# A change to a kernel

A Trainium2 kernel in Tile. Each change is traced through the code before it is run; then its result is given, and at the end why.

## The inputs

From the reference program:

~~~python
D_MODEL = 1024
BATCH = 1
SEQ = 128
DEPTH = 2
DEC_BATCH = 1
DEC_SEQ = 512
PAST_LEN = 128
GRID_W = 64
CHUNK = 128
Q_BLOCK = 128
A_WIDTH = D_MODEL // 2
A_GROUPS = 4
A_GC = A_WIDTH // A_GROUPS
HEAD_DIM = 64
N_Q = (D_MODEL // 2) // HEAD_DIM
N_KV = N_Q // 4
GQA = N_Q // N_KV
Q_W = N_Q * HEAD_DIM
KV_W = N_KV * HEAD_DIM
ROPE_THETA = 10000.0
C_HEAD = 64
C_WIDTH = D_MODEL // 2
C_HEADS = C_WIDTH // C_HEAD
DECAY_LORA = 64
AAA_LORA = 64
GATE_LORA = 128
N_DIR = 2
RWKV_FEAT = 3 * C_WIDTH + DECAY_LORA + AAA_LORA
GN_EPS = 64e-5
N_BRANCH = 3
D_FF = 4 * D_MODEL
ALPHA = (2 * DEPTH) ** 0.25
BETA = (8 * DEPTH) ** -0.25
IN_SIZES = (A_WIDTH, A_WIDTH, Q_W, KV_W, KV_W, 3 * C_WIDTH, N_DIR * (DECAY_LORA + AAA_LORA), GATE_LORA, N_BRANCH * D_MODEL)
IN_COLS = A_WIDTH * 2 + Q_W + 2 * KV_W + 3 * C_WIDTH + N_DIR * (DECAY_LORA + AAA_LORA) + GATE_LORA + N_BRANCH * D_MODEL
kernel_name = 'hybrid_diffusion_gmlp_gqa_rwkv7_step'
_first_inputs = setup_inputs
~~~

The reference program's inputs, by name, type and shape:

~~~text
x_prompt: float32 [1, 128, 1024]
x_sample: float32 [1, 512, 1024]
cache_k: float32 [1, 2, 128, 2, 64]
cache_v: float32 [1, 2, 128, 2, 64]
state_wkv: float32 [1, 2, 2, 8, 64, 64]
c: float32 [1, 1024]
c_ctx: float32 [1024]
w_ada: float32 [2, 1024, 6144]
b_ada: float32 [2, 6144]
w_in: float32 [2, 1024, 6784]
sgu_ln_g: float32 [2, 512]
sgu_ln_b: float32 [2, 512]
sgu_w: float32 [2, 4, 128, 128]
sgu_b: float32 [2, 4, 128]
q_norm: float32 [2, 64]
k_norm: float32 [2, 64]
rwkv_mu: float32 [2, 2, 1664]
rwkv_w0: float32 [2, 2, 512]
rwkv_w2: float32 [2, 2, 64, 512]
rwkv_a0: float32 [2, 2, 512]
rwkv_a2: float32 [2, 2, 64, 512]
rwkv_k_k: float32 [2, 512]
rwkv_k_a: float32 [2, 512]
rwkv_r_k: float32 [2, 8, 64]
rwkv_g2: float32 [2, 128, 512]
rwkv_lnx_g: float32 [2, 512]
rwkv_lnx_b: float32 [2, 512]
w_branch: float32 [2, 3, 512, 1024]
w_out: float32 [2, 1024, 1024]
ln1_g: float32 [2, 1024]
ln1_b: float32 [2, 1024]
w_up: float32 [2, 1024, 4096]
w_down: float32 [2, 4096, 1024]
ln2_g: float32 [2, 1024]
ln2_b: float32 [2, 1024]
~~~

## The kernel

This version passes the check below. Parts that the changes do not touch are left out, as marked.

~~~python
import math
from contextlib import ExitStack
from itertools import chain, islice
import numpy as np
import concourse.bass as bass
import concourse.tile as tile
from concourse import mybir
from concourse._compat import with_exitstack
F32 = mybir.dt.float32
F32R = mybir.dt.float32r
AF = mybir.ActivationFunctionType
ALU = mybir.AluOpType
AX = mybir.AxisListType
D = 1024
DEPTH = 2
NP, NS = 128, 512
NTOK = NP + NS
NT = NTOK // 128
HALF = NTOK // 2
KT = D // 128
ALPHA = (2 * DEPTH) ** 0.25
KAPPA = 0.5 * math.exp(-0.5)
NCH = NTOK // 64
NI = 2 * NCH
CG = 11
POOLT = (3,)
PRO = (1, 0, 1)
ORDER = ((0, 1), (1, 1), (0, 1), (-1, 1), (-1, 1), (0, 1), (1, 1))
GORD = (((0, 4), (4, 4), (8, 2)), ((8, 2), (4, 4), (0, 4)))
HORD = (((8, 2), (4, 4), (0, 4)), ((0, 4), (4, 4), (8, 2)))
WORD = (((8, 2), (0, 8)), ((0, 8), (8, 2)))
LASTP = (0, 1, 2)
DVEK, PREX = (5, 5), True
EARLY = 2
ADAR, FIRST = (12, 3), 5
RS, AFW = (), 512
FILL, FILLA, NG, CUT = 1, 4, 24, 256
K13 = ["e0", "e1", "e2", "e3", "e4", "w", "w", "Ld", "ec", "bon", "bon", "Y0", "Y1"]
RAWB, WB = 3, 3
class Two(list):
    cut = HALF
    def of(self, h, x):
        return x[:, self.cut:NTOK] if h else x[:, 0:self.cut]
    def at(self, h):
        return self[h][:, 0:NTOK - self.cut if h else self.cut]
class Net:
    def __init__(self, ctx, tc, a, outs, depth):
        self.tc, self.nc, self.a, self.outs, self.depth = tc, tc.nc, a, outs, depth
        P = lambda **k: ctx.enter_context(tc.tile_pool(**k))
# ... lines 50 to 52 left out
        self.w = P(name="w", bufs=2)
        self.big = P(name="big", bufs=2)
        self.kp = P(name="kp", bufs=1)
        self.sm = P(name="sm", bufs=2)
        self.dram = P(name="dram", bufs=1, space=bass.MemoryType.DRAM)
# ... lines 58 to 63 left out
    def nm(self, s):
        self.n += 1
        return f"{s}{self.n}"
    def K(self, tag, dt=F32, n=640):
        return self.kp.tile([128, n], dt, tag=tag, name=self.nm(tag), bufs=2 if tag in ("w", "bon", "f", "P", "Q") else 1,
                            padded_shape=[128, 650])
    def even16(self):
        k = [self.K(t, F32R) for t in K13]
        r = self.rav([128, 3, NTOK], F32R)
        return k[:9] + [r[:, 0], r[:, 1], r[:, 2]] + k[9:]
    def odd16(self):
        slots = [self.L([128, 6, NTOK], F32R), self.L([128, 6, NTOK], F32R), self.rav([128, 3, NTOK], F32R)]
        return [s[:, i, :] for s in slots for i in range(s.shape[1])] + [self.big1("R1", [128, NTOK], F32R)]
    def rav(self, shape, dt=F32):
        return self.big.tile(shape, dt, tag="RAV", name=self.nm("RAV"))
    def A(self, s="pa", which=None):
        if which is None:
            self.turn = which = 1 - self.turn
        return Two([self.bank(2 * which + h, s) for h in range(2)])
    def bank(self, i, s):
        return self.psA.tile([128, 512], F32, tag=f"A{i}", name=self.nm(s))
    def D(self, s="pd"):
        return self.psD.tile([128, 512], F32, tag="D", name=self.nm(s))
    def Sp(self, s="ps"):
        return self.psS.tile([128, 512], F32, tag="S", name=self.nm(s))
    def B(self, s="pb"):
        return self.psB.tile([128, 512], F32, tag="B", name=self.nm(s))
    def S(self, shape, s="s", dt=F32, bufs=None):
        return self.sm.tile(shape, dt, tag=s, name=self.nm(s), **({"bufs": bufs} if bufs else {}))
    def L(self, shape, dt=F32):
        return self.big.tile(shape, dt, tag="L", name=self.nm("L"), padded_shape=None)
    def big1(self, tag, shape, dt=F32):
        return self.big.tile(shape, dt, tag=tag, name=self.nm(tag), bufs=1)
    def load(self, out, in_):
        self.nc.sync.dma_start(out=out, in_=in_)
    def wsplit(self, src, extra=False):
        return [self.whalf(src[:, 512 * i:512 * i + 512], extra) for i in range(2)]
    def whalf(self, src, extra=False):
        nc = self.nc
        raw = self.w.tile([128, 512], F32, tag="raw", name=self.nm("raw"), bufs=RAWB)
# ... lines 104 to 108 left out
        else:
            hi = self.w.tile([128, 512], F32R, tag="hi", name=self.nm("hi"), bufs=WB)
            lo = self.w.tile([128, 512], F32R, tag="lo", name=self.nm("lo"), bufs=WB)
        self.split(raw, hi, lo)
        return hi, lo
    def mm_k(self, ps, w, k, x):
        c = slice(128 * (k % 4), 128 * (k % 4) + 128)
        for h in range(2):
            for p, (w_, x_) in enumerate(((w[0], x[0]), (w[0], x[1]), (w[1], x[0]))):
                self.nc.tensor.matmul(ps[h][:, 0:HALF], w_[:, c], x_[:, HALF * h:HALF * h + HALF],
                                      start=(k == 0 and p == 0), stop=(k == KT - 1 and p == 2))
    def mm_fm(self, ps, wb, xs, halves=(0, 1)):
        nc = self.nc
        n = len(xs)
        for h in halves:
            for k, (xh, xl) in enumerate(xs):
                hi, lo = wb[k // 4]
                c = slice(128 * (k % 4), 128 * (k % 4) + 128)
                for p, (w, x) in enumerate(((hi, xh), (hi, xl), (lo, xh))):
                    nc.tensor.matmul(ps.at(h), w[:, c], ps.of(h, x), start=(k == 0 and p == 0), stop=(k == n - 1 and p == 2))
# ... lines 129 to 150 left out
    def tm_out(self):
        a, b = self.A("tm"), self.five("tm")
        return [a[t % 2][:, 256 * (t // 2):256 * (t // 2) + 256] for t in range(4)] + [b[:, 0:256]]
    def wtm(self, src):
        return [b for kh in range(2) for b in self.wsplit(src[kh].rearrange("p k c -> p (k c)"))]
    def mm_tm(self, out, wbs, xs):
        nc = self.nc
        n = len(xs)
        for k, t in [(k, t) for k in range(n) for t in range(NT)]:
            xh, xl = xs[k]
            hi, lo = wbs[k // 2]
            c = slice(256 * (k % 2), 256 * (k % 2) + 256)
            ts = slice(128 * t, 128 * t + 128)
            alone = t == 4
            for p, (x, w) in enumerate(((xh, hi), (xh, lo), (xl, hi))):
                nc.tensor.matmul(out[t], x[:, ts], w[:, c], start=(k == 0 and p == 0 and (alone or t < 2)),
                                 stop=(k == n - 1 and p == 2 and (alone or t > 1)))
    def tm_last(self, srcs, xs, slots):
# ... lines 169 to 180 left out
        for t in range(NT):
            ts = slice(128 * t, 128 * t + 128)
            for cb in range(2):
                o = out[t][:, 256 * cb:256 * cb + 256]
                for k in range(n):
# ... lines 186 to 188 left out
                    for p, (x, w) in enumerate(((xh, hi), (xh, lo), (xl, hi))):
                        nc.tensor.matmul(o, x[:, ts], w[:, c], start=(k == 0 and p == 0), stop=(k == n - 1 and p == 2))
            yield t, out[t]
    def ev(self, ps, t):
        return [(ps.of(h, t), ps.at(h)) for h in range(2)]
    def split(self, x, hi, lo):
        self.nc.scalar.activation(hi, x, AF.Copy)
        self.nc.vector.tensor_sub(lo, x, hi.bitcast(F32))
    def consts(self):
        nc, a = self.nc, self.a
        c = self.c = {}
        cT = self.const.tile([128, KT, 2], F32, name="cT")
        self.load(cT, a["cT"])
        sg = self.const.tile([128, KT, 2], F32, name="c_sg")
# ... lines 203 to 209 left out
        c["neghalf"] = self.const.tile([128, 16], F32, name="neghalf")
        nc.gpsimd.memset(c["neghalf"], -0.5)
    def consts2(self, names):
        nc, a, c = self.nc, self.a, self.c
        for name in names:
            narrow = name in ("maskf", "maskr", "E")
            t = self.K("f") if narrow else self.const.tile(list(a[name].shape), F32, name=f"c_{name}")
            if narrow:
                n = math.prod(a[name].shape[1:])
                t = t[0:a[name].shape[0], 0:n]
                self.load(t, a[name].rearrange("p a b -> p (a b)") if name == "E" else a[name])
                c[name] = self.const.tile(list(a[name].shape), mybir.dt.bfloat16, name=f"c_{name}")
                nc.gpsimd.tensor_copy(c[name].rearrange("p a b -> p (a b)") if name == "E" else c[name], t)
            else:
                self.load(t, a[name])
                c[name] = t
        if "ident" in names:
            c["one"] = self.const.tile([128, 64], F32, name="one")
            nc.gpsimd.memset(c["one"], 1.0)
            c["neg"] = self.const.tile([128, 128], F32R, name="neg")
            nc.vector.tensor_scalar(c["neg"], c["ident"], 0.0, -1.0, ALU.mult, ALU.add)
            c["wl"] = self.const.tile([128, 2, 128], F32R, name="wl")
            for i in range(2):
                nc.gpsimd.memset(c["wl"].bitcast(F32)[64 - 64 * i:128 - 64 * i, i], 0.0)
        if "E" in names:
            c["scanf"] = self.const.tile([128, NTOK], mybir.dt.bfloat16, name="scanf")
            nc.gpsimd.memset(c["scanf"], 1.0)
            nc.gpsimd.memset(c["scanf"][:, ::64], 0.0)
    def rstd(self, out, var, eps, n, scale=1.0):
        nc = self.nc
        (nc.vector if n in RS else nc.gpsimd).tensor_scalar(out, var, scale, eps, ALU.mult, ALU.add)
        nc.gpsimd.tensor_tensor(out=out, in0=out, in1=self.c["neghalf"][:, 0:n], op=ALU.pow)
    def ada_block(self, l, cb, acc, ws, tmp=None):
        nc, a, cs = self.nc, self.a, self.c["silu"]
        for k in range(KT):
            if k:
# ... lines 246 to 259 left out
        ps = self.D("ada")
# ... lines 261 to 272 left out
    def layer_params(self, l):
# ... lines 274 to 276 left out
        def new(shape, s):
            return self.lay.tile(shape, F32, tag=s, name=self.nm(s))
# ... lines 279 to 290 left out
        for src, dst, m, b in (("w0", "w0h", 0.5, 0.0), ("a0", "a0h", 0.5, 0.0), ("k_k", "nkk", -1.0, 0.0),
                               ("k_k", "hkk", 0.5, 0.0), ("k_a", "hka", 0.5, 0.0), ("k_a", "oka", -0.5, 1.0)):
            c[dst] = new([128, c[src].shape[1]], dst)
            nc.gpsimd.tensor_scalar(c[dst], c[src], m, b, ALU.mult, ALU.add)
    def scale_bias(self, l, sh, sc, g=None, b=None):
        nc, c = self.nc, self.lc[l]
        scale, bias = self.S([128, KT, 2], "hsc", bufs=2), self.S([128, KT, 2], "hbi", bufs=2)
        nc.vector.tensor_scalar(scale, c[f"mod{sc}"], 1.0, None, ALU.add)
        if True:
            gb = lambda t: t.unsqueeze(2).to_broadcast([128, KT, 2])
            nc.vector.tensor_tensor(out=bias, in0=scale, in1=gb(b), op=ALU.mult)
            nc.vector.tensor_add(bias, bias, c[f"mod{sh}"])
            nc.vector.tensor_tensor(out=scale, in0=scale, in1=gb(g), op=ALU.mult)
        return scale, bias
    def h4(self):
        return self.hp_.tile([128, 4, NTOK], F32R, tag="h", name=self.nm("h"))
    def new_hT(self):
        g = [(self.h4(), self.h4()) for _ in range(2)]
        return g, [(g[k // 4][0][:, k % 4, :], g[k // 4][1][:, k % 4, :]) for k in range(KT)]
# ... lines 310 to 332 left out
        cs = [self.K("P"), self.K("P")]
# ... lines 334 to 387 left out
    def attn_core(self, l):
# ... lines 389 to 391 left out
        def bank():
            turn[0] ^= 1
            return self.bank(2 + turn[0], "at")
        for g in range(2):
            kk = self.big1("F6", [128, 2, 768], F32R)
            kh, kl = kk[:, 0], kk[:, 1]
            V = self.big1("V", [128, 6, 64])
# ... lines 399 to 416 left out
            for t in range(NT):
# ... lines 418 to 449 left out
                for k in range(nk):
# ... lines 451 to 456 left out
                    PT = self.K("Q")[:, 0:512] if k else den
# ... lines 458 to 465 left out
                    nc.tensor.matmul(o[64 * h:64 * h + 64, 256:512], c["one"], d4[:, h], start=True, stop=True)
# ... lines 467 to 513 left out
    def ln_stats(self, x, nch, eps):
        nc = self.nc
        st = self.S([128, 2, 6], "bn")
        n = x.shape[1] // nch
        for i in range(nch):
            nc.vector.bn_stats(st[:, i, :], x[:, n * i:n * i + n])
        mv = self.S([128, 2], "mv")
        nc.vector.bn_aggr(mv, st[:, 0:nch, :].rearrange("p a b -> p (a b)"))
        rs, nm = self.S([128, 1], "rsd"), self.S([128, 1], "nmr")
        self.rstd(rs, mv[:, 1:2], eps, 1)
        nc.vector.scalar_tensor_tensor(nm, mv[:, 0:1], -1.0, rs, ALU.mult, ALU.mult)
        return rs, nm
    def pad_evac(self, raw, ps):
        nc = self.nc
        nc.gpsimd.memset(raw[:, 0:1], 0.0)
        nc.gpsimd.memset(raw[:, 129:130], 0.0)
        nc.gpsimd.memset(raw[:, 642:643], 0.0)
        nc.scalar.activation(raw[:, 1:129], ps[0][:, 0:128], AF.Copy)
        nc.scalar.activation(raw[:, 130:2 + ps.cut], ps[0][:, 128:ps.cut], AF.Copy)
        nc.scalar.activation(raw[:, 2 + ps.cut:642], ps.at(1), AF.Copy)
    def shift(self, d, raw, mu, omu, dst):
        nc = self.nc
        for s0, n0, n1 in ((1, 0, 128), (130, 128, 640)):
            n = n1 - n0
            o = dst(n0, n1)
            nb = s0 + (1 if d else -1)
            v = (lambda ap: ap.rearrange("p (c t) -> p c t", t=64)) if len(o.shape) == 3 else (lambda ap: ap)
            nc.scalar.activation(o, v(raw[:, s0:s0 + n]), AF.Copy, scale=omu)
            nc.vector.scalar_tensor_tensor(o, v(raw[:, nb:nb + n]), mu, o, ALU.mult, ALU.add)
    def rwkv_proj(self, l, hT, tiles, pre=()):
        nc, a, c, lc = self.nc, self.a, self.c, self.lc[l]
        outs = self.fm_blocks([a["win_f"][l, i].rearrange("p k c -> p (k c)") for i in tiles], hT, tiles[0] == 0 and not pre, pre)
        for i, ps in zip(tiles, outs):
# ... lines 547 to 582 left out
    def head_pair(self, l, hp):
        nc, a, lc = self.nc, self.a, self.lc[l]
        s = {}
        s["bon"] = self.K("bon")
        s["Y"] = {}
        self.hs[hp] = s
        return s
# ... lines 590 to 623 left out
    def unit(self, l, hp, d):
# ... lines 625 to 633 left out
        raw = self.K("w", n=643)
        self.load(raw, self.rk[l][3 + 3 * hp + 0])
        self.shift(d, raw, col(mu, m(0)), col(omu, m(0)), lambda n0, n1: r[:, n0:n1])
        raw = self.K("w", n=643)
# ... lines 638 to 672 left out
        one, last = (0, 64) if d == 0 else (64, 0)
        nc.gpsimd.memset(ec[:, :, one:one + 1], 1.0)
        nc.scalar.activation(ec[:, :, own], ch(cw), AF.Exp, scale=-KAPPA)
        edge = self.S([128, NCH], "edge", bufs=2)
        nc.gpsimd.tensor_copy(edge, ec[:, :, last])
        nc.scalar.activation(cw, cw, AF.Exp, scale=KAPPA)
        yield
        RAV = self.rav([128, NCH, 3, 64])
        BK = self.big.tile([128, NCH, 2, 64], F32, tag="BK", name=self.nm("BK"), bufs=1)
        raw = self.K("w", n=643)
# ... lines 683 to 693 left out
        nc.vector.tensor_tensor(out=Kv, in0=ch(ta), in1=ch(cw), op=ALU.mult)
        nc.scalar.activation(k, k, AF.Square, scale=col(lc["k_k"], hp))
        ss = self.K("e4")[0:2, 0:640]
        s4 = ss.rearrange("h (f c t) -> h c f t", f=2, t=32)
        ps = self.B("ss")
        for h in range(2):
            nc.tensor.matmul(ps[64 * h:64 * h + 2, 0:HALF], c["blk1"][:, 129:131], k[:, HALF * h:HALF * h + HALF], start=True, stop=True)
        for h in range(2):
            nc.scalar.activation(s4[:, 5 * h:5 * h + 5], ps[64 * h:64 * h + 2, 0:HALF].rearrange("p (c f t) -> p c f t", f=2, t=32), AF.Copy)
        ssd = self.dram.tile([2, NCH, 2, 32], F32, name=self.nm("ssd"))
        self.load(ssd.rearrange("f c h t -> h (f c) t"), ss.rearrange("h (g t) -> h g t", t=32))
        nc.vector.scalar_tensor_tensor(r, r, col(lc["r_k"], hp), ta, ALU.mult, ALU.mult)
        rb = r if d else bon
        rb3 = ch(rb)
        for h in range(2):
            ps = self.B("bo")
            nc.tensor.matmul(ps[:, 0:HALF], c["blk1"][:, 0:128], r[:, HALF * h:HALF * h + HALF], start=True, stop=True)
            s0 = slice(5 * h, 5 * h + 5)
            nc.vector.tensor_tensor(out=rb3[:, s0, :], in0=ps[:, 0:HALF].rearrange("p (c t) -> p c t", t=64), in1=Vv[:, s0, :], op=ALU.mult)
        if d:
            nc.gpsimd.tensor_tensor(out=bon, in0=bon, in1=r, op=ALU.add)
        yield
        G = self.units["G", d] = self.units.get(("G", d)) or self.L([128, NCH, 6, 64])
        Ga = G[:, :, 4:6, :]
        mask = c["maskf" if d == 0 else "maskr"]
        for c0, n in GORD[d]:
            pg = [self.B("g"), self.B("g")]
            for j in range(n):
                for h in range(2):
                    pr = slice(64 * h, 64 * h + 64)
                    nc.tensor.matmul(pg[h][:, 128 * j:128 * j + 128], BK[pr, c0 + j].rearrange("p s t -> p (s t)"),
                                     RAV[pr, c0 + j, 0:2, :].rearrange("p s t -> p (s t)"), start=True, stop=True)
            for h in range(2):
                nc.vector.tensor_tensor(out=G[:, c0:c0 + n, 3:6:2, :] if h else G[:, c0:c0 + n, 1:5:3, :],
                                        in0=pg[h][:, 0:128 * n].rearrange("p (c s n) -> p c s n", s=2, n=64),
                                        in1=mask.rearrange("p (s n) -> p s n", s=2).unsqueeze(1).to_broadcast([128, n, 2, 64]), op=ALU.mult)
        for c0, n in GORD[d]:
            pk = self.B("bk")
            for j in range(n):
                nc.tensor.transpose(pk[:, 128 * j:128 * j + 128], BK[:, c0 + j].rearrange("p s t -> p (s t)"), c["ident"])
            kv = pk[:, 0:128 * n].rearrange("p (c h k) -> p c h k", c=n, h=2)
            nc.scalar.activation(G[:, c0:c0 + n, 0:4:2, :], kv, AF.Copy)
        yield
        ad = self.dram.tile([2, NI, 32, 32], F32, name=self.nm("ad"))
        for f in range(2):
            fs = slice(32 * f, 32 * f + 32)
            for h in range(2):
                self.load(ad[f].rearrange("(c h) s t -> s c h t", h=2)[:, :, h, :], Ga[fs, :, h, fs])
        NB = 2 * NI
        raw = self.big.tile([3 * NB, 1024], F32, tag="ab", name=self.nm("ab"))
        n2 = self.S([3 * NB, 32], "n2")
        for g in range(3):
            gs = slice(g * NB, g * NB + NB)
            self.load(raw[gs], ad.rearrange("f i s t -> (f i) (s t)"))
            self.load(n2[gs], ssd.rearrange("f c h t -> (f c h) t"))
        nc.vector.tensor_scalar(n2, n2, 1e-24, None, ALU.max)
        nc.vector.reciprocal(n2, n2)
        Am = raw.rearrange("p (s t) -> p s t", s=32)
        nc.vector.tensor_tensor(out=Am, in0=Am, in1=n2.unsqueeze(1).to_broadcast([3 * NB, 32, 32]), op=ALU.mult)
        nc.gpsimd.memset(raw[:, 0:1024:33], 1.0)
        T = self.S([3 * NB, CG, 32], "T", bufs=2)
        Pm = self.S([3 * NB, CG, 32], "Pm", bufs=2)
        nc.vector.tensor_tensor(out=T, in0=c["E"], in1=n2.unsqueeze(1).to_broadcast([3 * NB, CG, 32]), op=ALU.mult)
        on_pool = u % 8 in POOLT
        eng = nc.gpsimd if on_pool else nc.vector
        for q in range(31):
            i, js = (q, slice(q + 1, 32)) if d == 0 else (31 - q, slice(0, 31 - q))
            sh = [3 * NB, CG, 31 - q]
            p = Pm[:, :, 0:31 - q]
            eng.tensor_tensor(out=p, in0=T[:, :, i:i + 1].to_broadcast(sh), in1=Am[:, i, js].unsqueeze(1).to_broadcast(sh), op=ALU.mult)
            eng.tensor_tensor(out=T[:, :, js], in0=T[:, :, js], in1=p, op=ALU.add)
        Tr = self.S([3 * NB, 32, CG], "Pm", bufs=2)
        nc.vector.tensor_copy(Tr, T.rearrange("p c i -> p i c"))
        td = self.dram.tile([2, NI, 32, 32], F32, name=self.nm("td"))
        tr = self.dram.tile([NI, 32, 32], F32, name=self.nm("tr"))
        tdv = td.rearrange("f i s t -> (f i) s t")
        for g in range(3):
            w = min(CG, 32 - CG * g)
            self.load(tdv[:, CG * g:CG * g + w, :], T[g * NB:g * NB + NB, 0:w, :])
            p0 = g * NB + d * NI
            self.load(tr[:, :, CG * g:CG * g + w], Tr[p0:p0 + NI, :, 0:w])
        yield
        X = self.units["X"] = self.units.get("X") or self.big1("X", [128, NI, 128])
        X4 = X.rearrange("p (c h) n -> p c h n", h=2)
        XA = X.rearrange("p (c h) (b n) -> p c (h b) n", h=2, b=2)[:, :, ::3, :]
        for c0, n in HORD[d]:
            ps = self.B("av")
            for j in range(n):
                nc.tensor.transpose(ps[:, 128 * j:128 * j + 128], RAV[:, c0 + j, 1:3, :].rearrange("p s t -> p (s t)"), c["ident"])
            pv = ps[:, 0:128 * n].rearrange("p (c h k) -> p c h k", c=n, h=2)
            for h in range(2):
                kc, vc = slice(64 * h, 64 * h + 64), slice(64 - 64 * h, 128 - 64 * h)
                nc.scalar.activation(XA[kc, c0:c0 + n, h, :], pv[0:64, :, h], AF.Copy)
                nc.scalar.activation(X4[64:128, c0:c0 + n, h, vc], pv[64:128, :, h], AF.Copy)
        for c0, n in WORD[d]:
            ps = self.B("w")
            for j in range(n):
                for h in range(2):
                    i = 2 * (c0 + j) + h
                    vc = slice(64 - 64 * h, 128 - 64 * h)
                    nc.tensor.matmul(ps[64 * h:64 * h + 64, 64 * j:64 * j + 64], Ga[64:128, c0 + j, h, :], X[64:128, i, vc], start=True, stop=True)
            for h in range(2):
                pr = slice(64 * h, 64 * h + 64)
                nc.scalar.activation(XA[pr, c0:c0 + n, 1 - h, :], ps[pr, 0:64 * n].rearrange("p (c k) -> p c k", c=n), AF.Copy)
        nc.gpsimd.memset(Ga[64:128], 0.0)
        for h in range(2):
            for f in range(2):
                self.load(Ga[64 * h + 32 * f:64 * h + 32 * f + 32, :, h, 32 * f:32 * f + 32], td[f].rearrange("(c h) s t -> s c h t", h=2)[:, :, h, :])
        yield
        a_, b_ = (0, 32) if d == 0 else (32, 0)
        fa, fb = slice(a_, a_ + 32), slice(b_, b_ + 32)
        ra, rb_ = ([slice(64 * h + o, 64 * h + o + 32) for h in range(2)] for o in (a_, b_))
        R1 = self.big1("R1", [128, NI * 32]).rearrange("p (i t) -> p i t", t=32)
        Z = R1
        self.load(R1[fa], tr.rearrange("i t s -> t i s"))
        ps = self.B("z1")
        for c_ in range(NCH):
            for h in range(2):
                nc.tensor.matmul(ps[rb_[h], 32 * c_:32 * c_ + 32], Ga[fa, c_, h, fb], R1[fa, 2 * c_ + h, :], start=True, stop=True)
        for h in range(2):
            nc.scalar.activation(Z[rb_[h], 0:NCH, :], ps[rb_[h], 0:32 * NCH].rearrange("p (i n) -> p i n", n=32), AF.Copy)
        nc.gpsimd.memset(Ga[0:64, :, 1, :], 0.0)
        ps = self.B("z2")
        for c_ in range(NCH):
            for h in range(2):
                nc.tensor.matmul(ps[ra[h], 32 * c_:32 * c_ + 32], Z[rb_[h], c_, :], Ga[rb_[h], c_, h, fb], start=True, stop=True)
        for h in range(2):
            nc.scalar.activation(Ga[ra[h], :, h, fb], ps[ra[h], 0:32 * NCH].rearrange("p (i n) -> p i n", n=32), AF.Copy)
        for c0, n in ((0, 2), (2, 4), (6, 4)) if d == 0 else ((6, 4), (0, 2), (2, 4)):
            ps = self.B("tx")
            for j in range(n):
                nc.tensor.matmul(ps[:, 128 * j:128 * j + 128].rearrange("p (b n) -> p b n", b=2), Ga[:, c0 + j].rearrange("p h n -> p (h n)"), XA[:, c0 + j], start=True, stop=True)
            for h in range(2):
                nc.scalar.activation(X4[0:64, c0:c0 + n, h, :], ps[64 * h:64 * h + 64, 0:128 * n].rearrange("p (i n) -> p i n", n=128), AF.Copy)
            nc.gpsimd.memset(XA[64:128, c0:c0 + n], 0.0)
        for c0 in (0, 2, 4, 6, 8) if d == 0 else (8, 0, 6, 4, 2):
            ps = self.B("xp")
            for j in range(2):
                for h in range(2):
                    i = 2 * (c0 + j) + h
                    o = 256 * j + 128 * h
                    nc.tensor.matmul(ps[:, o:o + 128], X[:, i, :], G[:, c0 + j, 2 * h:2 * h + 2, :].rearrange("p s n -> p (s n)"), start=True, stop=True)
            p5 = ps.rearrange("p (c h s n) -> p c h s n", c=2, h=2, s=2)
            for h in range(2):
                kr, vr = slice(64 * h, 64 * h + 64), slice(64 - 64 * h, 128 - 64 * h)
                sc, yc = h, 1 - h
                o4 = G[:, c0:c0 + 2, 2 * h:2 * h + 2]
                nc.vector.tensor_tensor(out=o4[kr, :, sc], in0=p5[kr, :, h, 0],
                                        in1=c["ident"][kr, kr].unsqueeze(1).to_broadcast([64, 2, 64]), op=ALU.add)
                nc.vector.tensor_tensor(out=o4[kr, :, yc], in0=p5[kr, :, h, 1], in1=R[kr, c0:c0 + 2, :], op=ALU.add)
            for h in range(2):
                vr = slice(64 - 64 * h, 128 - 64 * h)
                sc, yc = h, 1 - h
                o4 = G[:, c0:c0 + 2, 2 * h:2 * h + 2]
                nc.scalar.activation(o4[vr, :, sc], p5[vr, :, h, 0], AF.Copy)
                nc.scalar.activation(o4[vr, :, yc], p5[vr, :, h, 1], AF.Copy)
        yield
        Y = pair["Y"][d] = self.K(f"Y{d}")
        St = self.S([128, 2, 2, 64], "q1k", bufs=2)
# ... lines 853 to 885 left out
    def gates(self, l, hT):
        nc, a = self.nc, self.a
        for i in range(24):
            wb = self.wsplit(a["win_f"][l, 19 + i].rearrange("p k c -> p (k c)"))
            ps = self.A("gl", 0 if i < NG else None)
            self.mm_fm(ps, wb, hT)
            t = self.K("f")
            for o, p in self.ev(ps, t):
                nc.scalar.activation(o, p, AF.Tanh, scale=0.5)
            self.load(self.gate[l][i], t)
            yield
# ... lines 897 to 917 left out
        gs = []
# ... lines 919 to 927 left out
    def merge_a(self, l):
        xa = self.branch_in(l, 0)
        for dp in range(4):
            for dt, g in enumerate(self.gated(l, 0, dp, xa)):
                self.load(self.part[l][2 * dp + dt], g)
            yield
    def merge_b(self, l):
        nc = self.nc
        xb = self.branch_in(l, 1)
        for dp in range(4):
            gb = self.gated(l, 1, dp, xb)
            for dt in range(2):
                acc = self.K("f")
                self.load(acc, self.part[l][2 * dp + dt])
                nc.gpsimd.tensor_tensor(out=acc, in0=acc, in1=gb[dt], op=ALU.add)
                self.load(self.part[l][2 * dp + dt], acc)
            yield
# ... lines 945 to 963 left out
    def res_start(self, l, which, xsrc):
        r = self.Res()
        nc, a = self.nc, self.a
        r.l, r.which = l, which
        X, BK, F6 = self.big1("X", [128, 2, 1024]), self.big1("BK", [128, 1024]), self.big1("F6", [128, 1024])
        r.y = [X[:, 0], X[:, 1], BK, F6, self.big.tile([128, 1024], F32, tag="ab", name=self.nm("y"))]
        r.st = self.S([128, NT, 4, 6], "rst", bufs=1)
        return r
    def res_rows(self, r, xsrc):
        nc, a = self.nc, self.a
        ln = "ln1" if r.which == 0 else "ln2"
        if r.which == 0:
            L = self.L([128, 7, 512])
            half = [L[:, i] for i in range(7)] + [self.big.tile([128, 512], F32, tag="ab", name=self.nm("row"))]
# ... lines 978 to 987 left out
    def res_x(self, r, t):
        for h in range(2):
            hs = slice(512 * h, 512 * h + 512)
            x = self.K(K13[8 + (2 * t + h) % 5])[:, 0:512]
            self.load(x, r.x(t)[:, hs])
            yield x, r.y[t][:, hs], h
    def res_add(self, r, t, cb, ps):
        nc = self.nc
        cs = slice(256 * cb, 256 * cb + 256)
        y = r.y[t][:, cs]
        tmp = self.S([128, 256], "q1k", bufs=2)
        nc.vector.tensor_tensor(out=tmp, in0=ps, in1=r.g[0 if t == 0 else 1][cb // 2][:, 256 * (cb % 2):256 * (cb % 2) + 256], op=ALU.mult)
        if r.which == 0:
            nc.vector.scalar_tensor_tensor(y, y, ALPHA, tmp, ALU.mult, ALU.add)
        else:
            nc.vector.tensor_add(y, y, tmp)
        nc.vector.bn_stats(r.st[:, t, cb, :], y)
# ... lines 1005 to 1009 left out
        rs, nm = self.S([128, 1], "rsd"), self.S([128, 1], "nmr")
# ... lines 1011 to 1045 left out
    def out_proj(self, l, mx, xsrc, xdst):
# ... lines 1047 to 1060 left out
        L = self.L([128, 7, 512], F32R)
# ... lines 1062 to 1064 left out
    def mlp(self, l, hT, xsrc, xdst, nxt, side):
        nc, a = self.nc, self.a
        r = self.res_start(l, 1, xsrc)
        NPC = 4
        for pc in range(NPC):
# ... lines 1070 to 1098 left out
            for cb in range(4):
                cs = slice(256 * cb, 256 * cb + 256)
                if pc == NPC - 1 and cb == 2:
                    R = self.rav([128, 3, NTOK], F32R)
# ... lines 1103 to 1126 left out
        for b, ps in enumerate(pss):
# ... lines 1128 to 1137 left out
    def ada_in(self, blocks, acc, ws):
        turn = [0]
        def w():
            turn[0] += 1
            return ws[turn[0] % len(ws)]
        for l, cb in blocks:
            yield from self.ada_block(l, cb, acc, w, lambda: self.K("w")[:, 0:512])
            yield
    def ada(self, blocks):
        for l, cb in blocks:
            acc = self.big.tile([128, 2, 512], F32, tag="ab", name=self.nm("acc"))
            yield from self.ada_block(l, cb, acc, lambda: self.K("P")[:, 0:512])
            yield
    def spread(self, main, n, side, m):
        i = 0
        for _ in main:
            i += 1
            for _ in range(m * i // n - m * (i - 1) // n):
                next(side, None)
            yield
        for _ in side:
            pass
    def steps(self, side, n):
        for _ in range(n):
            if next(side, None) == "late":
                break
    def mix(self, *gens):
        n = max(c for _, c in gens)
        for i in range(n + 1):
            for g, c in gens:
                for _ in range((i + 1) * c // n - i * c // n):
                    next(g, None)
        for g, _ in gens:
            for _ in g:
                pass
    def run(self):
        nc, a, tc = self.nc, self.a, self.tc
        self.lc = {}
        dt = lambda s, n: self.dram.tile(s, F32, name=n)
# ... lines 1177 to 1198 left out
        self.layer_params(0)
        self.consts2(("ident", "blk1"))
        mods = self.lc[0]
        weights = lambda g: [self.whalf(win(i)[:, 512 * g:512 * g + 512], g == 1 and i < 2) for i in range(3)]
# ... lines 1203 to 1205 left out
        for g in range(2):
            for _ in first:
                pass
            gs = slice(4 * g, 4 * g + 4)
            nc.vector.tensor_scalar(sc[:, gs], mods["mod1"][:, gs], 1.0, None, ALU.add)
            hi, lo = hT[0][g]
            for q in range(4):
# ... lines 1213 to 1217 left out
            if g == 0:
                xload(1)
                wt = [(b, 0, 3, self.rav([128, 3, NTOK])[:, :, 0:512]) for b in range(2)]
                X = self.big1("X", [128, 5, 512])
                wt += [(0, 3, 3, X[:, 0:3]), (1, 3, 3, self.big1("F6", [128, 3, 512])),
                       (0, 6, 2, X[:, 3:5]), (1, 6, 2, self.big1("BK", [128, 2, 512]))]
                first = self.ada_first(1, wt)
                w1 = weights(1)
                next(first)
            for k in range(4 * g, 4 * g + 4):
                for ps, w in zip(pre, w1 if g else ws):
                    self.mm_k(ps, w, k, hT[1][k])
        self.consts2(("maskf", "maskr", "E"))
        hT = hT[1]
        for l in range(dp):
            end = l == dp - 1
            self.five = self.D
            if l == 0:
                X = self.big1("X", [128, 5, 512])
# ... lines 1237 to 1244 left out
            if l == 0:
                F6 = self.big1("F6", [128, 3, 512])
                side = self.ada_in([(0, cb) for cb in range(4 + EARLY, 10)], F6[:, 0:2], [F6[:, 2], self.big1("qs", [128, 512])])
            for i, _ in enumerate(chain(self.gates(l, hT), self.merge_a(l), self.merge_b(l))):
                if i >= ADAR[0]:
                    for _ in range(ADAR[1]):
                        next(side, None)
            for _ in side:
                pass
# ... lines 1254 to 1263 left out
PP = [("mu", 26), ("w0", 8), ("a0", 8), ("k_k", 4), ("k_a", 4), ("r_k", 4), ("lnx_g", 4), ("lnx_b", 4),
      ("ln1_g", 8), ("ln1_b", 8), ("ln2_g", 8), ("ln2_b", 8)]
def pack(x):
# ... lines 1267 to 1284 left out
    o["wbr"] = c(f("w_branch").reshape(dp, 3, 4, 128, 4, 2, 128).transpose(0, 1, 4, 3, 5, 2, 6))
    o["wout"] = c(f("w_out").reshape(dp, 2, 4, 128, 4, 256).transpose(0, 4, 1, 3, 2, 5))
    o["wup"] = c(f("w_up").reshape(dp, KT, 128, 32, 128).transpose(0, 3, 2, 1, 4))
    o["wdn"] = c(f("w_down").reshape(dp, 4, 2, 4, 128, 4, 256).transpose(0, 1, 5, 2, 4, 3, 6))
    col = lambda n: f(n).reshape(dp, -1, 128)
    mu = f("rwkv_mu")
    mk = mu[:, :, 0:1536].reshape(dp, 2, 3, 4, 128).transpose(0, 1, 3, 2, 4).reshape(dp, 24, 128)
    parts = [mk, mu[:, :, 1536:], col("rwkv_w0"), col("rwkv_a0"), col("rwkv_k_k"), col("rwkv_k_a"), col("rwkv_r_k"),
             col("rwkv_lnx_g"), col("rwkv_lnx_b"), col("ln1_g"), col("ln1_b"), col("ln2_g"), col("ln2_b")]
    o["pp"] = c(np.concatenate(parts, 1).transpose(0, 2, 1))
    o["sguT"] = c(f("sgu_w").transpose(0, 3, 1, 2))
    o["wa2"] = c(np.concatenate([f("rwkv_w2"), f("rwkv_a2")], 2))
    ck = f("cache_k")[0].transpose(0, 3, 2, 1)
    o["cacheT"] = c(np.concatenate([ck, ck], 1))
    o["s0"] = c(f("state_wkv")[0].transpose(0, 1, 2, 4, 3))
    return o
def shape_constants():
    f4 = np.float32
    o = {"ident": np.eye(128, dtype=f4)}
    b = np.zeros((128, 133), f4)
    b[:64, :64] = b[64:, 64:128] = 1
    b[:, 128] = 1
# ... lines 1307 to 1309 left out
    o["blk1"] = b
    s, t = np.arange(64)[:, None], np.arange(64)[None, :]
    for n, r, a in (("maskf", s <= t, s < t), ("maskr", s >= t, s > t)):
        m = np.concatenate([r, a], 1).astype(f4)
        o[n] = np.concatenate([m, m], 0)
    e = np.zeros((3, 2 * NI, CG, 32), f4)
    for g in range(3):
        for j in range(CG):
            if CG * g + j < 32:
                e[g, :, j, CG * g + j] = 1
    o["E"] = e.reshape(6 * NI, CG, 32)
    inv = f4(10000.0) ** (-np.arange(0, 32, 2, dtype=f4) / f4(32))
    cos, sin = np.ones((NTOK, 64), f4), np.zeros((NTOK, 64), f4)
    pos = np.arange(NS)
    for x, p in enumerate((pos // 64, pos % 64)):
        ang = p.astype(f4)[:, None] * inv[None, :]
        for h in range(2):
            cs = slice(32 * x + 16 * h, 32 * x + 16 * h + 16)
            cos[NP:, cs] = np.cos(ang)
            sin[NP:, cs] = np.sin(ang) * (1 if h else -1)
    for n, v in (("cos", cos), ("sin", sin)):
        o[n] = np.ascontiguousarray(v.reshape(NT, 128, 64).transpose(1, 0, 2))
    return o
@with_exitstack
def kernel_body(ctx: ExitStack, tc: tile.TileContext, a, outs, depth=DEPTH):
    Net(ctx, tc, a, outs, depth).run()
_OUTS = [("y_prompt", (1, NP, D)), ("y_sample", (1, NS, D)), ("new_k", (1, DEPTH, NP, 2, 64)),
         ("new_v", (1, DEPTH, NP, 2, 64)), ("new_s", (1, DEPTH, 2, 8, 64, 64))]
def kernel(**inputs):
# ... lines 1339 to 1342 left out
    for name, v in {**pack(inputs), **shape_constants()}.items():
        v = np.ascontiguousarray(v)
        arrays[f"in_{name}_dram"] = v
        a[name] = nc.dram_tensor(f"in_{name}_dram", v.shape, mybir.dt.from_np(v.dtype), kind="ExternalInput").ap()
    for name, shape in _OUTS:
        outs[name] = nc.dram_tensor(f"out_{name}_dram", shape, F32, kind="ExternalOutput").ap()
    with tile.TileContext(nc, schedule_with_timeline_sim=True) as tc:
        kernel_body(tc, a, outs)
    r = _run(nc, [arrays], core_ids=[0])
    return tuple(r.results[0][f"out_{name}_dram"] for name, _ in _OUTS)
~~~

## The check

Each version is built for the chip and then run in the instruction-level simulator with its race detector on. The run must end, and the outputs must be finite and agree with the reference within bounds. A version can fail by a data race, a semaphore race, a deadlock, NaN or inf, wrong values, a read of memory that it has not written, or a refusal by the build. The simulator fills memory that was never written with NaN and refuses most reads of bytes that still belong to an earlier tile. Tile gives a tile its slot at its first write; tiles of one tag take their slots in the order in which the code first writes them, while other ready work may be reordered; a deadlock over slots is found when the kernel is built.

## Change 1, to the kernel above

~~~diff
--- before.py
+++ after.py
@@ -22,8 +22,8 @@
 KAPPA = 0.5 * math.exp(-0.5)
 NCH = NTOK // 64
 NI = 2 * NCH
-CG = 11
-POOLT = (3,)
+SB = 16
+NB = 64 // SB
 PRO = (1, 0, 1)
 ORDER = ((0, 1), (1, 1), (0, 1), (-1, 1), (-1, 1), (0, 1), (1, 1))
 GORD = (((0, 4), (4, 4), (8, 2)), ((8, 2), (4, 4), (0, 4)))
@@ -212,7 +212,7 @@
     def consts2(self, names):
         nc, a, c = self.nc, self.a, self.c
         for name in names:
-            narrow = name in ("maskf", "maskr", "E")
+            narrow = name in ("maskf", "maskr", "E", "offd")
             t = self.K("f") if narrow else self.const.tile(list(a[name].shape), F32, name=f"c_{name}")
             if narrow:
                 n = math.prod(a[name].shape[1:])
@@ -694,14 +694,14 @@
         nc.vector.tensor_tensor(out=Kv, in0=ch(ta), in1=ch(cw), op=ALU.mult)
         nc.scalar.activation(k, k, AF.Square, scale=col(lc["k_k"], hp))
         ss = self.K("e4")[0:2, 0:640]
-        s4 = ss.rearrange("h (f c t) -> h c f t", f=2, t=32)
+        s4 = ss.rearrange("h (f c t) -> h c f t", f=NB, t=SB)
         ps = self.B("ss")
         for h in range(2):
             nc.tensor.matmul(ps[64 * h:64 * h + 2, 0:HALF], c["blk1"][:, 129:131], k[:, HALF * h:HALF * h + HALF], start=True, stop=True)
         for h in range(2):
-            nc.scalar.activation(s4[:, 5 * h:5 * h + 5], ps[64 * h:64 * h + 2, 0:HALF].rearrange("p (c f t) -> p c f t", f=2, t=32), AF.Copy)
-        ssd = self.dram.tile([2, NCH, 2, 32], F32, name=self.nm("ssd"))
-        self.load(ssd.rearrange("f c h t -> h (f c) t"), ss.rearrange("h (g t) -> h g t", t=32))
+            nc.scalar.activation(s4[:, 5 * h:5 * h + 5], ps[64 * h:64 * h + 2, 0:HALF].rearrange("p (c f t) -> p c f t", f=NB, t=SB), AF.Copy)
+        ssd = self.dram.tile([NB, NCH, 2, SB], F32, name=self.nm("ssd"))
+        self.load(ssd.rearrange("f c h t -> h (f c) t"), ss.rearrange("h (g t) -> h g t", t=SB))
         nc.vector.scalar_tensor_tensor(r, r, col(lc["r_k"], hp), ta, ALU.mult, ALU.mult)
         rb = r if d else bon
         rb3 = ch(rb)
@@ -734,44 +734,32 @@
             kv = pk[:, 0:128 * n].rearrange("p (c h k) -> p c h k", c=n, h=2)
             nc.scalar.activation(G[:, c0:c0 + n, 0:4:2, :], kv, AF.Copy)
         yield
-        ad = self.dram.tile([2, NI, 32, 32], F32, name=self.nm("ad"))
-        for f in range(2):
-            fs = slice(32 * f, 32 * f + 32)
+        ad = self.dram.tile([NB, NI, SB, SB], F32, name=self.nm("ad"))
+        for f in range(NB):
+            fs = slice(SB * f, SB * f + SB)
             for h in range(2):
                 self.load(ad[f].rearrange("(c h) s t -> s c h t", h=2)[:, :, h, :], Ga[fs, :, h, fs])
-        NB = 2 * NI
-        raw = self.big.tile([3 * NB, 1024], F32, tag="ab", name=self.nm("ab"))
-        n2 = self.S([3 * NB, 32], "n2")
-        for g in range(3):
-            gs = slice(g * NB, g * NB + NB)
-            self.load(raw[gs], ad.rearrange("f i s t -> (f i) (s t)"))
-            self.load(n2[gs], ssd.rearrange("f c h t -> (f c h) t"))
+        ab = self.big.tile([NB * NI, 4, SB, SB], F32, tag="ab", name=self.nm("ab"))
+        Am, T, Pm, Tr = (ab[:, i] for i in range(4))
+        n2 = self.S([NB * NI, SB], "n2")
+        self.load(Am.rearrange("p s t -> p (s t)"), ad.rearrange("f i s t -> (f i) (s t)"))
+        self.load(n2, ssd.rearrange("f c h t -> (f c h) t"))
         nc.vector.tensor_scalar(n2, n2, 1e-24, None, ALU.max)
         nc.vector.reciprocal(n2, n2)
-        Am = raw.rearrange("p (s t) -> p s t", s=32)
-        nc.vector.tensor_tensor(out=Am, in0=Am, in1=n2.unsqueeze(1).to_broadcast([3 * NB, 32, 32]), op=ALU.mult)
-        nc.gpsimd.memset(raw[:, 0:1024:33], 1.0)
-        T = self.S([3 * NB, CG, 32], "T", bufs=2)
-        Pm = self.S([3 * NB, CG, 32], "Pm", bufs=2)
-        nc.vector.tensor_tensor(out=T, in0=c["E"], in1=n2.unsqueeze(1).to_broadcast([3 * NB, CG, 32]), op=ALU.mult)
-        on_pool = u % 8 in POOLT
-        eng = nc.gpsimd if on_pool else nc.vector
-        for q in range(31):
-            i, js = (q, slice(q + 1, 32)) if d == 0 else (31 - q, slice(0, 31 - q))
-            sh = [3 * NB, CG, 31 - q]
-            p = Pm[:, :, 0:31 - q]
-            eng.tensor_tensor(out=p, in0=T[:, :, i:i + 1].to_broadcast(sh), in1=Am[:, i, js].unsqueeze(1).to_broadcast(sh), op=ALU.mult)
-            eng.tensor_tensor(out=T[:, :, js], in0=T[:, :, js], in1=p, op=ALU.add)
-        Tr = self.S([3 * NB, 32, CG], "Pm", bufs=2)
+        sh = [NB * NI, SB, SB]
+        nc.vector.tensor_tensor(out=Am, in0=Am, in1=n2.unsqueeze(1).to_broadcast(sh), op=ALU.mult)
+        nc.vector.tensor_tensor(out=T, in0=c["E"], in1=n2.unsqueeze(1).to_broadcast(sh), op=ALU.mult)
+        for q in range(SB - 1):
+            i, js, cs = (q, slice(q + 1, SB), slice(0, q + 1)) if d == 0 else (SB - 1 - q, slice(0, SB - 1 - q), slice(SB - 1 - q, SB))
+            sh = [NB * NI, q + 1, SB - 1 - q]
+            p = Pm[:, cs, 0:SB - 1 - q]
+            nc.vector.tensor_tensor(out=p, in0=T[:, cs, i:i + 1].to_broadcast(sh), in1=Am[:, i, js].unsqueeze(1).to_broadcast(sh), op=ALU.mult)
+            nc.vector.tensor_tensor(out=T[:, cs, js], in0=T[:, cs, js], in1=p, op=ALU.add)
         nc.vector.tensor_copy(Tr, T.rearrange("p c i -> p i c"))
-        td = self.dram.tile([2, NI, 32, 32], F32, name=self.nm("td"))
-        tr = self.dram.tile([NI, 32, 32], F32, name=self.nm("tr"))
-        tdv = td.rearrange("f i s t -> (f i) s t")
-        for g in range(3):
-            w = min(CG, 32 - CG * g)
-            self.load(tdv[:, CG * g:CG * g + w, :], T[g * NB:g * NB + NB, 0:w, :])
-            p0 = g * NB + d * NI
-            self.load(tr[:, :, CG * g:CG * g + w], Tr[p0:p0 + NI, :, 0:w])
+        td = self.dram.tile([NB, NI, SB, SB], F32, name=self.nm("td"))
+        tr = self.dram.tile([NB, NI, SB, SB], F32, name=self.nm("tr"))
+        for o, t in ((tr, Tr), (td, T)):
+            self.load(o.rearrange("f i s t -> (f i) s t"), t)
         yield
         X = self.units["X"] = self.units.get("X") or self.big1("X", [128, NI, 128])
         X4 = X.rearrange("p (c h) n -> p c h n", h=2)
@@ -795,30 +783,48 @@
             for h in range(2):
                 pr = slice(64 * h, 64 * h + 64)
                 nc.scalar.activation(XA[pr, c0:c0 + n, 1 - h, :], ps[pr, 0:64 * n].rearrange("p (c k) -> p c k", c=n), AF.Copy)
-        nc.gpsimd.memset(Ga[64:128], 0.0)
+        R1 = self.big1("R1", [128, NCH * 64])
+        D, E = R1.rearrange("p (i t) -> p i t", t=SB * 2), R1.rearrange("p (c t) -> p c t", t=64)
+        W = self.S([128, NCH, 64], "tW", bufs=1)
+        nc.gpsimd.memset(D[0:64], 0.0)
+        nc.gpsimd.memset(W, 0.0)
+        for f in range(NB):
+            fs, gs = slice(SB * f, SB * f + SB), slice(SB * (f % 2), SB * (f % 2) + SB)
+            self.load(D[fs, :, gs], tr[f].rearrange("i t s -> t i s"))
+        for f in range(NB):
+            fs = slice(SB * f, SB * f + SB)
+            for h in range(2):
+                self.load(W[64 * h + SB * f:64 * h + SB * f + SB, :, fs], td[f].rearrange("(c h) s t -> s c h t", h=2)[:, :, h, :])
+        yield
+        Z = self.S([128, NCH, 64], "tZ", bufs=1)
+        halves = ((0, 8), (8, 2))
+        for c0, n in halves:
+            ps = self.B("z1")
+            for j in range(n):
+                for f in range(2):
+                    for h in range(2):
+                        o = 64 * j + 32 * f
+                        nc.tensor.matmul(ps[64 * h:64 * h + 64, o:o + 32], Ga[32 * f:32 * f + 32, c0 + j, h, :],
+                                         D[32 * f:32 * f + 32, 2 * (c0 + j) + h, :], start=True, stop=True)
+            nc.vector.tensor_tensor(out=Z[:, c0:c0 + n, :], in0=ps[:, 0:64 * n].rearrange("p (c t) -> p c t", t=64),
+                                    in1=c["offd"].unsqueeze(1).to_broadcast([128, n, 64]), op=ALU.mult)
         for h in range(2):
-            for f in range(2):
-                self.load(Ga[64 * h + 32 * f:64 * h + 32 * f + 32, :, h, 32 * f:32 * f + 32], td[f].rearrange("(c h) s t -> s c h t", h=2)[:, :, h, :])
-        yield
-        a_, b_ = (0, 32) if d == 0 else (32, 0)
-        fa, fb = slice(a_, a_ + 32), slice(b_, b_ + 32)
-        ra, rb_ = ([slice(64 * h + o, 64 * h + o + 32) for h in range(2)] for o in (a_, b_))
-        R1 = self.big1("R1", [128, NI * 32]).rearrange("p (i t) -> p i t", t=32)
-        Z = R1
-        self.load(R1[fa], tr.rearrange("i t s -> t i s"))
-        ps = self.B("z1")
-        for c_ in range(NCH):
-            for h in range(2):
-                nc.tensor.matmul(ps[rb_[h], 32 * c_:32 * c_ + 32], Ga[fa, c_, h, fb], R1[fa, 2 * c_ + h, :], start=True, stop=True)
-        for h in range(2):
-            nc.scalar.activation(Z[rb_[h], 0:NCH, :], ps[rb_[h], 0:32 * NCH].rearrange("p (i n) -> p i n", n=32), AF.Copy)
-        nc.gpsimd.memset(Ga[0:64, :, 1, :], 0.0)
-        ps = self.B("z2")
-        for c_ in range(NCH):
-            for h in range(2):
-                nc.tensor.matmul(ps[ra[h], 32 * c_:32 * c_ + 32], Z[rb_[h], c_, :], Ga[rb_[h], c_, h, fb], start=True, stop=True)
-        for h in range(2):
-            nc.scalar.activation(Ga[ra[h], :, h, fb], ps[ra[h], 0:32 * NCH].rearrange("p (i n) -> p i n", n=32), AF.Copy)
+            nc.gpsimd.memset(Ga[64 * h:64 * h + 64, :, 1 - h, :], 0.0)
+        for r in range(NB - 1):
+            x, end = E if r else W, r == NB - 2
+            for c0, n in halves:
+                cs = slice(c0, c0 + n)
+                ps = self.B("z2")
+                for j in range(n):
+                    for h in range(2):
+                        hr = slice(64 * h, 64 * h + 64)
+                        nc.tensor.matmul(ps[hr, 64 * j:64 * j + 64], Z[hr, c0 + j, :], x[hr, c0 + j, :], start=True, stop=True)
+                pv = ps[:, 0:64 * n].rearrange("p (c t) -> p c t", t=64)
+                if not end:
+                    nc.scalar.activation(E[:, cs, :], pv, AF.Copy)
+                for h in range(2 if end else 1):
+                    hr = slice(64 * h, 64 * h + 64) if end else slice(0, 128)
+                    nc.vector.tensor_tensor(out=Ga[hr, cs, h, :] if end else W[hr, cs, :], in0=pv[hr], in1=W[hr, cs, :], op=ALU.add)
         for c0, n in ((0, 2), (2, 4), (6, 4)) if d == 0 else ((6, 4), (0, 2), (2, 4)):
             ps = self.B("tx")
             for j in range(n):
@@ -1227,7 +1233,7 @@
             for k in range(4 * g, 4 * g + 4):
                 for ps, w in zip(pre, w1 if g else ws):
                     self.mm_k(ps, w, k, hT[1][k])
-        self.consts2(("maskf", "maskr", "E"))
+        self.consts2(("maskf", "maskr", "E", "offd"))
         hT = hT[1]
         for l in range(dp):
             end = l == dp - 1
@@ -1312,12 +1318,9 @@
     for n, r, a in (("maskf", s <= t, s < t), ("maskr", s >= t, s > t)):
         m = np.concatenate([r, a], 1).astype(f4)
         o[n] = np.concatenate([m, m], 0)
-    e = np.zeros((3, 2 * NI, CG, 32), f4)
-    for g in range(3):
-        for j in range(CG):
-            if CG * g + j < 32:
-                e[g, :, j, CG * g + j] = 1
-    o["E"] = e.reshape(6 * NI, CG, 32)
+    o["E"] = np.broadcast_to(np.eye(SB, dtype=f4), (NB * NI, SB, SB))
+    j = np.arange(64) // SB
+    o["offd"] = np.tile((j[:, None] != j[None, :]).astype(f4), (2, 1))
     inv = f4(10000.0) ** (-np.arange(0, 32, 2, dtype=f4) / f4(32))
     cos, sin = np.ones((NTOK, 64), f4), np.zeros((NTOK, 64), f4)
     pos = np.arange(NS)
~~~

### Trace

1. The hunks, in order.
- Constants: `CG`, `POOLT` go; `SB = 16`, `NB = 4`, so `NB * NI` = 80.
- `consts2`: "offd" joins the narrow bf16 constants, staged through tag "f".
- `s4`, `ssd`: blocks of 16 tokens, `ssd` is [4, 10, 2, 16].
- Solve: `ad`, `td`, `tr` are [4, 20, 16, 16]. `Am, T, Pm, Tr` share one "ab" tile [80, 4, 16, 16], and the loop runs 15 trips on VectorE.
- Assembly: `R1` viewed as `D` and `E`, new tags "tW" and "tZ", new "z1" and "z2" matmuls in tag "B" PSUM tiles, new memsets of `Ga`.
- `run`, `shape_constants`: "offd" loaded, `E` is [80, 16, 16], `offd` is [128, 64].
- No hand-written semaphore is touched.

2. Constants. `offd` stages as `t[0:128, 0:64]` and takes the non-"E" branch of both conditionals. `E` stages as [80, 256], inside the 640 columns. `kernel` applies `np.ascontiguousarray(v)` to the broadcast view. The old local `NB = 2 * NI` is deleted, so the global 4 is what `unit` sees throughout.

3. Norms. `s4[:, 0:5]` is [2, 5, 4, 16] = 320 = `HALF`, matching the PSUM view `(c f t)`. `ssd` as `h (f c) t` is [2, 40, 16], and `ss` as `h g t` is [2, 40, 16]. The reload `(f c h) t` gives 80 rows, in the same order as `(f i)` of `ad` with i = 2c + h.

4. Solve, d = 0. At q = 0: `cs` 0:1, `js` 1:16, `sh` [80, 1, 15]. At q = 7: `cs` 0:8, `js` 8:16. At q = 14: `cs` 0:15, `js` 15:16, [80, 15, 1]. For d = 1, q = 0: i = 15, `js` 0:15, `cs` 15:16, and at q = 14: i = 1, `cs` 1:16.
Is `Pm` read before it is written? Each trip writes `p` and then reads the same `p`. `T` is written whole from `c["E"]`, and `Tr` whole by the copy. The removed memset set the diagonal of `Am`, which `Am[:, i, js]` never includes because `js` excludes i. The tile is 4096 B per partition, as before.

5. `D` and `W`. `D` is [128, 20, 32]. `memset(D[0:64])` precedes the loads, which land at f = 0: partitions 0:16, columns 0:16; f = 1: 16:32, 16:32; f = 2: 32:48, 0:16; f = 3: 48:64, 16:32. The "z1" matmuls read only `D[0:64]`. `W` is zeroed whole and then gets its diagonal blocks. `E[:, cs, :]` is written on all 128 partitions at r = 0 before `x = E` is read at r = 1.
Does the write of `E` destroy `D` too early? Both "z1" halves read `D` earlier in the code, in the same tile, and Tile tracks that write-after-read.

6. "z1" placement. With `c0, n = (0, 8)`, one tile `ps = self.B("z1")` is [128, 512] fp32, a single 2 KiB bank. Trip j = 0:
- f = 0, h = 0: operands on partitions 0:32, output partitions 0:64, columns 0:32.
- f = 0, h = 1: operands 0:32, output 64:128, columns 0:32.
- f = 1, h = 0: operands `Ga[32:64, ...]` and `D[32:64, ...]`, output 0:64, columns 32:64.
- f = 1, h = 1: operands 32:64, output 64:128, columns 32:64.
Trip j = 7 ends at columns 480:512, inside the bank, and the second half covers 0:128.
Do two row tiles write one bank and quadrant? The Trainium skill, "TensorE: Matmul & The Clock Gate", states that the row position comes from the operands' start partition and that matmuls in distinct row groups run concurrently, starting a few nanoseconds apart. Here f = 0 is row tile 0 and f = 1 is row tile 32, all with K = 32, M = 64. The first and third matmuls both write quadrants 0 and 1 of the same bank.

7. Is anything ordering them? They write disjoint columns, so no data dependency links them. Tile gives two TensorE instructions queue order only. The Trainium skill, "PSUM — Partial Sum Buffer", states that different row tiles cannot access one bank at the same time, that software must synchronise them, and that such writes into one bank and quadrant raise the collision error at four or more fp32 columns. These are 32 columns wide. Start and completion in program order do not prevent overlap in time. The removed "z1" loop read only `fa`, one row tile, and in the removed "z2" each row tile `rb_[h]` had its own quadrant `ra[h]`. No printed line separates f = 0 from f = 1, so this is a bank conflict in the first "z1" group of every unit.

8. New "z2". Operands `Z[hr]`, `x[hr]` and output `ps[hr]` share `hr`, so row tile 0 writes quadrants 0 and 1 and row tile 64 writes quadrants 2 and 3. The same PSUM page treats different quadrants of a bank as usable at once, which leaves this weaker than step 7. At r = 0 and 1, ScalarE and VectorE both read `pv`; Tile serialises two engines on one bank of a tile. Each VectorE add has one PSUM input and one SBUF input, which is legal.

9. Values. `Z` is (rows of `Ga`)ᵀ times block-diagonal `Tr`, masked by `offd`, so `Zᵀ x` = Td·A_off·x. The rounds give `E` = M·W0, M²·W0, and M³·W0 at `end`, each added to `W`. With four blocks M⁴ = 0, so the series is complete. At r = 0, `x = W` is read by the matmuls of a half before that half's add, and the halves cover disjoint chunks.
`memset(Ga[0:64, :, 1, :])` follows the "z1" reads in code order, and `Ga[hr, cs, h, :]` is then written whole. `for r in range(NB - 1)` rebinds `r`; the printed lines after it use `R`, while the end of `unit` is left out.

10. Space. Added in `sm`: 2560 + 2560 = 5120 B. Removed: "T" and "Pm" at 11·32·4 = 1408 B, two slots each, 5632 B, and "n2" shrinks from 128 B to 64 B. `c_E` falls from 704 B to 512 B, and `offd` adds 128 B. The total does not grow.

11. Slots. `R1` is now first written one `yield` earlier and held across it, with `bufs=1`, as is "tW". How `rwkv` interleaves units is left out, so a slot cycle cannot be shown from the printed lines.

12. Weighing. Shapes, first writes, values and space hold. A slot deadlock at build time is only possible and rests on unseen lines. The "z1" writes from row tiles 0 and 32 into one bank and quadrant pair are present on every schedule, with no wait between them. The forecast is failure by a PSUM bank conflict, reported as a race; a refusal of the same pattern at build time is the next most likely form.

Verdict before the run: it fails with a data race (chance of passing: 17 in 100).

### Result

The version failed with a data race.

~~~text
PsumBankConflict: PSUM bank conflict (core 0): PE WRITE(z1358_2273) and the earlier PE WRITE(z1358_2273) both use PSUM bank 7, partitions 0-31, and nothing orders them: the earlier instruction is PE instruction #945 and engine PE is only synchronized with PE instructions through #923. PSUM collision: two Tensor Engine matmuls from different row tiles (stationary operands at SBUF partitions 0 and 32, tiling mode 32x64) write the same PSUM bank quadrant (partitions 0-63 and 0-63) without ordering. The PE array runs different row tiles of one tiling mode concurrently; on trn2 this is NRT error 1004 (PSUM_COLLISION) at 4 or more fp32 columns per matmul and silently wrong sums at 1-2 columns.
Prior Instruction I-2274 :  PE Matmult wait:S[Activation_49]>=168 out=[dt.float32@z1358_2273_set:[[512, 64], [1, 32]]] in=[dt.float32@R1260_1810_set:[[640, 32], [1, 32]], dt.float32@L156_1066_set+256:[[3840, 32], [1, 64]]] start_tensor_calc=True stop_tensor_calc=True tile_size=(32, 64) tile_position=(0, 0) 
Current Instruction I-2276 :  PE Matmult wait:S[DMAHW1_49]>=304 out=[dt.float32@z1358_2273_set+32:[[512, 64], [1, 32]]] in=[dt.float32@R1260_1810_set+20480:[[640, 32], [1, 32]], dt.float32@L156_1066_set+123136:[[3840, 32], [1, 64]]] start_tensor_calc=True stop_tensor_calc=True tile_size=(32, 64) tile_position=(32, 0) 
~~~

## Why change 1 failed

Another version passed the same check. Against the failing version:

~~~diff
--- before.py
+++ after.py
@@ -798,16 +798,14 @@
         yield
         Z = self.S([128, NCH, 64], "tZ", bufs=1)
         halves = ((0, 8), (8, 2))
-        for c0, n in halves:
+        for f in range(2):
+            fs = slice(32 * f, 32 * f + 32)
             ps = self.B("z1")
-            for j in range(n):
-                for f in range(2):
-                    for h in range(2):
-                        o = 64 * j + 32 * f
-                        nc.tensor.matmul(ps[64 * h:64 * h + 64, o:o + 32], Ga[32 * f:32 * f + 32, c0 + j, h, :],
-                                         D[32 * f:32 * f + 32, 2 * (c0 + j) + h, :], start=True, stop=True)
-            nc.vector.tensor_tensor(out=Z[:, c0:c0 + n, :], in0=ps[:, 0:64 * n].rearrange("p (c t) -> p c t", t=64),
-                                    in1=c["offd"].unsqueeze(1).to_broadcast([128, n, 64]), op=ALU.mult)
+            for j in range(NCH):
+                for h in range(2):
+                    nc.tensor.matmul(ps[64 * h:64 * h + 64, 32 * j:32 * j + 32], Ga[fs, j, h, :], D[fs, 2 * j + h, :], start=True, stop=True)
+            nc.vector.tensor_tensor(out=Z[:, :, fs], in0=ps[:, 0:32 * NCH].rearrange("p (c t) -> p c t", t=32),
+                                    in1=c["offd"][:, fs].unsqueeze(1).to_broadcast([128, NCH, 32]), op=ALU.mult)
         for h in range(2):
             nc.gpsimd.memset(Ga[64 * h:64 * h + 64, :, 1 - h, :], 0.0)
         for r in range(NB - 1):
~~~

The fault is the new "z1" loop. One `ps = self.B("z1")`, a single [128, 512] fp32 bank, takes matmuls for both values of `f`. At j = 0, the first matmul (f = 0, h = 0) has its operands at partition 0 and writes `ps[0:64, 0:32]`. The third (f = 1, h = 0) has them at partition 32 and writes `ps[0:64, 32:64]`. These are I-2274 at `tile_position=(0, 0)` and I-2276 at `(32, 0)` with output offset `+32`. The columns are disjoint, so no data dependency orders them; the waits shown are on Activation and DMA semaphores.

The deciding rule: two row tiles of one tiling mode must not write one bank and quadrant unordered. The message states it, and so does the Trainium skill, "PSUM — Partial Sum Buffer". In the passing kernel "z1" read only `fa`, one row tile, and "z2" gave each row tile its own quadrant `ra[h]`.

The repair makes `for f in range(2)` the outer loop with `ps = self.B("z1")` inside it. Each PSUM tile is then written only from `Ga[fs, ...]` and `D[fs, ...]`, one row tile, over 32·10 = 320 columns. Two live tiles hold different banks, and a reused slot waits for the evacuation into `Z`, so this is a cure. The failing version would also fail on a chip: at 32 columns the same page gives error 1004.

The trace in hindsight. Steps 6 and 7 decided it: step 6 named the first and third matmuls of trip j = 0, the pair in the message, and step 7 supplied the row-tile rule.

Step 11, and the remark on `r` in step 9, rested on left-out lines and claimed nothing from them. The run reached the simulator, so the slot deadlock and the build refusal left open in step 12 did not occur. The passing version keeps the new "z2" loop, the rebinding of `r` and the `R1`, "tW" and "tZ" tiles, so the checker accepts them; no run on a chip is shown. The trace named no second fault.

To carry over. When a change packs matmuls with K below 128 into one PSUM tile, list each one's operand start partition and output quadrants. Two different start partitions in one tiling mode writing the same quadrant of that bank unordered collide even on disjoint columns; separate tiles, or a wait or an explicit drain between them, cure it.
